# A change to a kernel

A Trainium2 kernel in Tile. Each change is traced through the code before it is run; then its result is given, and at the end why.

## The inputs

From the reference program:

~~~python
D_MODEL = 1024
BATCH = 1
SEQ = 1024
DEPTH = 2
CHUNK = 64
N_EVEN = (DEPTH + 1) // 2
N_ODD = DEPTH // 2
MIX_W = D_MODEL
A_HEADS = 8
A_HD = 64
A_W = A_HEADS * A_HD
A_DECAY_R = 32
A_AAA_R = 32
A_MV_R = 32
A_GATE_R = 96
A_COLS = 3 * A_W + A_DECAY_R + A_AAA_R + A_GATE_R
A_SPLITS = (A_W, 2 * A_W, 3 * A_W, 3 * A_W + A_DECAY_R, 3 * A_W + A_DECAY_R + A_AAA_R)
RWKV_LN_EPS = 64e-5
B_W = MIX_W - A_W
B_GROUPS = 8
B_GD = B_W // B_GROUPS
SGU_BLOCK = 128
SGU_LN_EPS = 1e-5
EVEN_COLS = A_COLS + 2 * B_W
C_HEADS = 8
C_HD = 64
C_W = C_HEADS * C_HD
D_HEADS = 4
D_HD = 128
D_W = D_HEADS * D_HD
D_CONV = 4
ODD_COLS = 4 * C_W + 4 * D_W + 2 * D_HEADS
D_FF = 2816
FFN_CONV = 3
NORM_EPS = 1e-6
kernel_name = 'hybrid_rwkv7_gmlp_hgrn2_gdn_trunk'
_first_inputs = setup_inputs
_narrow_inputs = setup_inputs
~~~

The reference program's inputs, by name, type and shape:

~~~text
x: float32 [1, 1024, 1024]
norm_mix_pre: float32 [2, 1024]
norm_mix_post: float32 [2, 1024]
norm_ffn_pre: float32 [2, 1024]
norm_ffn_post: float32 [2, 1024]
ev_w_in: float32 [1, 1024, 2720]
ev_w_out: float32 [1, 1024, 1024]
rwkv_mu: float32 [1, 1696]
rwkv_w0: float32 [1, 512]
rwkv_w_up: float32 [1, 32, 512]
rwkv_a0: float32 [1, 512]
rwkv_a_up: float32 [1, 32, 512]
rwkv_g_up: float32 [1, 96, 512]
rwkv_k_k: float32 [1, 512]
rwkv_k_a: float32 [1, 512]
rwkv_r_k: float32 [1, 8, 64]
rwkv_ln_g: float32 [1, 512]
rwkv_ln_b: float32 [1, 512]
rwkv_vres_down: float32 [0, 1024, 32]
rwkv_vres_up: float32 [0, 32, 512]
rwkv_v0: float32 [0, 512]
sgu_ln_g: float32 [1, 512]
sgu_ln_b: float32 [1, 512]
sgu_w: float32 [1, 8, 128, 128]
sgu_b: float32 [1, 8, 128]
od_w_in: float32 [1, 1024, 4104]
od_w_out: float32 [1, 1024, 1024]
hgrn_lb_logits: float32 [1, 512]
hgrn_norm_g: float32 [1, 512]
gdn_conv_w: float32 [1, 4, 1536]
gdn_a_log: float32 [1, 4]
gdn_dt_bias: float32 [1, 4]
gdn_norm_g: float32 [1, 128]
ffn_w_in: float32 [2, 1024, 5632]
ffn_conv_w: float32 [2, 3, 2816]
ffn_conv_b: float32 [2, 2816]
ffn_w_out: float32 [2, 2816, 1024]
~~~

## The kernel

This version passes the check below. Parts that the changes do not touch are left out, as marked.

~~~python
import bisect
import math
from contextlib import ExitStack
import concourse.bass as bass
import concourse.tile as tile
from concourse import bass_utils, mybir
from concourse.masks import make_identity
F32 = mybir.dt.float32
F32R = mybir.dt.float32r
AF = mybir.ActivationFunctionType
ALU = mybir.AluOpType
AX = mybir.AxisListType
PSUM = bass.MemoryType.PSUM
DRAM = bass.MemoryType.DRAM
P = 128
T = 1024
D = 1024
KT = D // P
TH = 512
NT = T // P
C = 64
NCH = TH // C
DFF = 2816
MFF = DFF // P
A_W = 512
A_COLS = 1696
KAPPA = 0.6065306597126334
I32 = mybir.dt.int32
TICK = 10.24 / 3
SAME = dict(vector=0.127, gpsimd=0.102, scalar=0.143)
EPS = 1e-6
BL = 64 * 65
TABLES = {}
# ... lines 34 to 37 left out
    def __init__(self, plan, name, eng):
        self.plan, self.name, self.eng = plan, name, eng
# ... lines 40 to 58 left out
PACE = 0.8
MARGIN = 1.0
ORDERED = ("tensor", "vector", "scalar", "gpsimd", "sync")
KEEP = ("",)
class Thread:
    def __init__(self, key, urgency, gen, kind=0):
        self.key, self.urgency, self.gen, self.kind = key, urgency, gen, kind
        self.dense = False
        self.piece, self.tiles, self.wake, self.cond, self.child, self.after = 0, 0, 0.0, None, None, ()
def family(key):
    return key[1] if key[0] == "base" else key
def fit_in(iv, t, c):
    i = len(iv)
    while i > 0 and iv[i - 1][1] > t:
        i -= 1
    while i < len(iv) and iv[i][0] < t + c:
        t = max(t, iv[i][1])
        i += 1
    iv.insert(i, (t, t + c))
    if len(iv) > 200:
        del iv[:100]
    return t
class Plan:
# ... lines 82 to 111 left out
    def touch(self, ap, n):
        for _ in range(n):
            self.access(ap, 0.0)
# ... lines 115 to 129 left out
        self.need, self.net, self.more, self.users = {}, {}, {}, {}
# ... lines 131 to 174 left out
                if out.shape[-1] <= 8 and ins[1].tensor.name.startswith("mhalf"):
# ... lines 176 to 192 left out
        def after(last):
            if last is None:
                return alone
            if last[:1] != tile[:1]:
                return alone + 0.094
            if tile:
                if last[1] != tile[1]:
                    return max(m, n) / 1200 + 0.006
                if last[2] != tile[2]:
                    return (m + n) / 1200
            return alone
        return tile, after
    def lag(self, a, b):
        if a == b:
            return 0.0
        if a == "dma":
            return 0.95
        return 0.25 if b == "tensor" else 0.2 if a == "tensor" else 0.165 if b == "gpsimd" else 0.13
    def place(self, eng, method, outs, ins, scaled=False, func=None):
        c = self.cost(eng, method, outs[0], ins, scaled)
        t = 0.0
# ... lines 214 to 229 left out
        def fit(t, c):
            i = len(iv) - 1
            while i > 0 and iv[i][0] >= t + c:
                i -= 1
            while i + 1 < len(iv) and iv[i + 1][0] < max(t, iv[i][1]) + c:
                i += 1
            return i, max(t, iv[i][1])
# ... lines 237 to 242 left out
        i, at = fit(t, c)
# ... lines 244 to 307 left out
    def safe(self, x, threads):
# ... lines 309 to 316 left out
        while wait:
            for k, (ms, y) in wait.items():
                if all(m[0] <= n for m, n in zip(ms, left)) and not any(a in wait for a in y.after) and not (
                        y.child and y.child.key in wait):
                    break
            else:
# ... lines 323 to 331 left out
    def spawn(self, key, gen):
        x = self.cur
        x.child = Thread((key, x.key), 0, gen, 1)
        self.seq += 1
        self.spawned[x.child.key] = x.key, self.seq, x.piece
        self.live.insert(self.live.index(x), x.child)
# ... lines 338 to 364 left out
class Trunk:
    kp, kahead, over, smooth = 4, 2, 1, 1
    def __init__(self, ctx, tc, a, out, past=True):
        if past is True:
            past = forecast(a)
        self.h, self.l = ([[None] * 2 for _ in range(KT)] for _ in range(2))
        self.tc, self.nc, self.a, self.out = tc, Plan(tc.nc, past, tc), a, out
        self.ctx = ctx
    def pool(self, name, bufs=1, space=None, ctx=None):
        kw = {} if space is None else {"space": space}
        return (ctx or self.ctx).enter_context(self.tc.tile_pool(name=name, bufs=bufs, **kw))
    def t(self, name, shape=(P, TH), dt=F32, tag=None):
        n = 1
        for x in shape[1:]:
            n *= x
        if tag is None:
            tag = next((g for g, size in (("S", 129), ("C", 260), ("B", 520)) if n <= size)) if n >= 100 else name
        n = self.nb.get(tag, 4)
        return self.nc.tile(self.tp.tile(list(shape), dt, tag=tag, name=name, bufs=n), tag, n)
    def bank(self, tag):
        n = self.nb[tag]
        return self.nc.tile(self.ps.tile([P, TH], F32, tag=tag, name=tag, bufs=n), tag, n)
    def pst(self):
        return self.bank("m")
    def setup(self):
# ... lines 390 to 394 left out
        self.ps = self.pool("ps", 1, PSUM)
        self.yd = [self.dp.tile([D, TH], F32, name=f"yd{i}") for i in range(2)]
        self.xd = [[self.dp.tile([D, TH], F32, name=f"xd{i}{f}") for f in range(2)] for i in range(3)]
        self.xrows = self.dp.tile([TH, D], F32, name="xrows")
        self.ident = cst.tile([P, P], F32, name="ident")
        make_identity(self.tc.nc, self.ident)
        self.mhalf = cst.tile([P, 8], F32, name="mhalf")
        nc.vector.memset(self.mhalf, -0.5)
        self.blk = cst.tile([P, P], F32, name="blk")
# ... lines 404 to 406 left out
        self.blkm = cst.tile([P, P], F32, name="blkm")
        nc.vector.tensor_scalar(out=self.blkm, in0=self.blk, scalar1=1.0 / 64, scalar2=None, op0=ALU.mult)
        self.ones = cst.tile([P, P], F32, name="ones")
        nc.vector.memset(self.ones, 1.0)
        self.sel = {1: self.ones[:, 0:1], 2: self.blk[:, 63:65]}
        self.cen = cst.tile([P, P], F32, name="cen")
        nc.vector.tensor_tensor(out=self.cen, in0=self.ident, in1=self.blkm, op=ALU.subtract)
        self.m128 = cst.tile([P, P], F32, name="m128")
# ... lines 415 to 420 left out
        self.mpair = cst.tile([P, P], F32, name="mpair")
# ... lines 422 to 424 left out
        self.eye2 = cst.tile([P, 64], F32, name="eye2")
        for b in (0, 64):
            nc.vector.tensor_copy(self.eye2[b:b + 64, :], self.ident[0:64, 0:64])
        self.lm = [cst.tile([P, 64], F32, name=f"lm{j}") for j in range(2)]
        self.ibufs, self.icount = {}, {}
        self.rst = cst.tile([P, NCH, C], F32, name="rst")
        nc.vector.memset(self.rst, 1.0)
        nc.vector.memset(self.rst[:, :, 0:1], 0.0)
        self.col = {}
        self.GT = cst.tile([P, NT, 4, 4], F32, name="GT")
        self.GE = cst.tile([P, 2, NT, 4], F32, name="GE")
        self.zl = cst.tile([P, 16], F32, name="zl")
        self.halo = cst.tile([P, 12, 3], F32, name="halo")
        self.fhalo = cst.tile([P, MFF, 2], F32, name="fhalo")
# ... lines 439 to 441 left out
        def square(name):
            return self.t(name, (64, 128))[:, 0:64]
# ... lines 444 to 463 left out
    def columns(self, part):
        nc, a, cst = self.nc, self.a, self.cst
        rows = []
        def add(names, ap):
            n = 1
            for x in ap.shape:
                n *= x
            rows.append((names, ap.rearrange("r d -> (r d)") if len(ap.shape) > 1 else ap, n // P))
# ... lines 472 to 495 left out
        for gi, g in enumerate(groups):
# ... lines 497 to 502 left out
            ct = cst.tile([P, P], F32, name=f"col{part}{gi}")
# ... lines 504 to 510 left out
        for n, c in (("hng", 0.5), ("gng", 0.5), ("w0", 0.5), ("a0", 0.5)):
            h = cst.tile([P, 8], F32, name="h" + n)
# ... lines 513 to 515 left out
        self.c1mu = cst.tile([P, 12], F32, name="c1mu")
# ... lines 517 to 519 left out
        for nb in (2, 4):
            self.ibufs[nb] = [self.dp.tile([2, 2 * nb, BL], F32, name=f"ir{nb}{i}") for i in range(4)]
# ... lines 522 to 524 left out
    def split(self, hi, lo, src):
        nc = self.nc
        nc.scalar.copy(hi, src)
        nc.vector.tensor_tensor(out=lo, in0=src, in1=hi.bitcast(F32), op=ALU.subtract)
    def wtile(self, tag, dt=F32R, nk=KT, cw=P):
        n = self.nb[tag]
        return self.nc.tile(self.wp.tile([P, nk, cw], dt, tag=tag, name=tag, bufs=n), tag, n)
# ... lines 532 to 536 left out
        def fetch():
            ks = parts[len(raws)]
            raw = self.wtile("wr", F32, len(ks), cw)
            r = r0 + ks[0] * P
            if load:
                load(raw, r, len(ks))
            else:
                nc.sync.dma_start(raw, w[r:r + len(ks) * P, c0:c0 + cw].rearrange("(k p) c -> p k c", p=P))
            raws.append(raw)
# ... lines 546 to 568 left out
    def hx(self, hf):
        return [(self.h[k][hf], self.l[k][hf]) for k in range(KT)]
    def hsplit(self, k, f, src):
        self.h[k][f], self.l[k][f] = self.t("h", dt=F32R), self.t("l", dt=F32R)
        if src is not None:
            self.split(self.h[k][f], self.l[k][f], src)
    def first_loads(self, hf):
        xss = [[self.t("xt") for q in range(2)] for i in range(4)]
        for i in range(4):
            t = hf * 4 + i
            for q in range(2):
                self.nc.sync.dma_start(xss[i][q], self.a["x"][0, t * P:(t + 1) * P, q * TH:(q + 1) * TH])
        return xss
# ... lines 582 to 608 left out
    def first_rows(self, hf, xss):
        nc = self.nc
        for k in range(KT):
            yield [xs[k // 4] for xs in xss]
            ps = self.pst()
            for i in range(4):
                nc.tensor.transpose(ps[:, i * P:(i + 1) * P], xss[i][k // 4][:, (k % 4) * P:(k % 4 + 1) * P], self.ident)
            o = self.t("xo")
            nc.scalar.copy(o, ps)
            nc.sync.dma_start(self.xd[2][hf][k * P:(k + 1) * P], o)
    def square_sum(self, s, x):
        sq = self.t("sq")
        self.nc.scalar.activation(sq, x, AF.Square)
        if s is None:
            return sq
        self.nc.vector.tensor_tensor(out=s, in0=s, in1=sq, op=ALU.add)
        return s
    def inv_rms(self, s):
        ps = yield from self.rsqrt(s, 1, 1.0 / D, EPS)
        rs = self.t("rs")
        self.nc.scalar.copy(rs, ps)
        return rs
    def turned(self, r, c):
        ps = self.pst()
        for i in range(4):
            self.nc.tensor.transpose(ps[:, i * P:(i + 1) * P], r[:, i * P:(i + 1) * P], self.ident)
        o = self.t("xo")
        self.nc.scalar.copy(o, ps)
        self.nc.sync.dma_start(self.xrows[:, c * P:(c + 1) * P].rearrange("(i p) c -> p i c", p=P),
                               o.rearrange("p (i c) -> p i c", i=4))
# ... lines 639 to 642 left out
        def load():
            c = len(xs)
            if c < KT:
                xs.append(self.t("xt"))
                nc.sync.dma_start(xs[c], xin[c * P:(c + 1) * P])
# ... lines 648 to 650 left out
        rs = yield from self.inv_rms(s)
# ... lines 652 to 666 left out
        rs = yield from self.inv_rms(s)
# ... lines 668 to 682 left out
        def load():
            c = len(xs)
            if c < KT:
                xs.append(self.t("xt"))
                nc.sync.dma_start(xs[c], self.xd[0][hf][c * P:(c + 1) * P])
# ... lines 688 to 691 left out
        rs = yield from self.inv_rms(s)
# ... lines 693 to 707 left out
    def last_rows(self, acc):
# ... lines 709 to 711 left out
        def turn(n):
            nonlocal first, banks
            if n % 4 == 0:
                banks = [self.pst() for i in range(4)]
            for i in range(4):
                nc.tensor.transpose(banks[i][:, n % 4 * P:(n % 4 + 1) * P], ya[n][:, i * P:(i + 1) * P], self.ident)
            if n == 3:
                first = [self.t("yq") for i in range(4)]
                for i in range(4):
                    nc.scalar.copy(first[i], banks[i])
# ... lines 722 to 739 left out
        yield xs, s, sq, ya[KT - 1], turn, lambda: (first, banks)
    def last_sum(self, xs, s, sq, ya, turn, parts):
        nc = self.nc
        self.nc.cur.urgency = 0
        yield [s]
        ps = self.pst()
# ... lines 746 to 756 left out
        for q, part in enumerate(parts()):
# ... lines 758 to 813 left out
        at = 0
# ... lines 815 to 845 left out
    def gelu2(self, x, tmp):
        nc = self.nc
        nc.scalar.activation(tmp, x, AF.Square)
        nc.vector.scalar_tensor_tensor(out=tmp, in0=tmp, scalar=1.0 / 0.044715, in1=x, op0=ALU.add, op1=ALU.mult)
        nc.scalar.activation(tmp, tmp, AF.Tanh, scale=0.044715 * (2.0 / math.pi) ** 0.5)
        nc.vector.scalar_tensor_tensor(out=x, in0=tmp, scalar=1.0, in1=x, op0=ALU.add, op1=ALU.mult)
    def inverse_base(self, Ap, nb, res):
        nc = self.nc
        n = 8 * nb
        PT = self.t("iPT", (P, 2, 16, 16))
        Q = PT[0:n, 0]
        nc.gpsimd.memset(Q, 0.0)
        nc.gpsimd.memset(Q.rearrange("p r c -> p (r c)")[:, 0:256:17], 1.0)
        B = self.dp.tile([2, nb, BL], F32, name=f"ib{nb}", bufs=8)
# ... lines 860 to 862 left out
        def blocks(v):
            return v.rearrange("b (k q) -> (b k) q", k=4)[:, 0:1024].rearrange("n (r c) -> n r c", c=64)[:, :, 0:16]
        yield [B]
        N = self.t("iN", (P, 16, 16))
# ... lines 867 to 878 left out
        R = self.ibufs[nb][self.icount[nb] % len(self.ibufs[nb])]
# ... lines 880 to 889 left out
    def inverse(self, Ap, R, nb):
        nc = self.nc
        W = nb * 64
        def each(fn):
            for b in range(nb):
                for r in (0, 64):
                    fn(slice(r, r + 64), b)
        def wide(t):
            return t[:, 0:W].rearrange("p (b c) -> p b c", c=64)
        Pm, Tm = R[:, 0], R[:, 1]
        for j in range(2):
            yield [Ap, Tm]
            ps = self.pst()
            pv = wide(ps)
            T0, P0 = Tm, Pm
            each(lambda s, b: nc.tensor.matmul(pv[s, b], Ap[s, b], T0[s, b], start=True, stop=True))
            U = self.t("iU", (P, nb, 64))
            nc.vector.tensor_tensor(out=U, in0=pv, in1=self.lm[j].unsqueeze(1).to_broadcast([P, nb, 64]), op=ALU.mult)
            yield [U]
            ps = self.pst()
            pp = ps[:, 0:2 * W].rearrange("p (g b c) -> p g b c", g=2, c=64)
            if j == 0:
                each(lambda s, b: nc.tensor.matmul(pp[s, 1, b], P0[s, b], U[s, b], start=True, stop=True))
            each(lambda s, b: nc.tensor.matmul(pp[s, 0, b], U[s, b], P0[s, b], start=True, stop=True))
            if j == 0:
                PT = self.t("iQ", (P, 2, nb, 64))
# ... lines 916 to 920 left out
        return Pm
    def rsqrt(self, x, heads, scale, eps):
        nc = self.nc
        n = x.shape[1] // P
        ps = self.pst()
        for i in range(n):
            nc.tensor.matmul(ps[:, i * heads:(i + 1) * heads], x[:, i * P:(i + 1) * P], self.sel[heads],
                             start=True, stop=True)
        r = self.t("rt", (P, 4))[:, 0:n * heads]
        nc.vector.tensor_scalar(out=r, in0=ps[:, 0:n * heads], scalar1=scale, scalar2=eps, op0=ALU.mult, op1=ALU.add)
        nc.gpsimd.tensor_tensor(out=r, in0=r, in1=self.mhalf[:, 0:n * heads], op=ALU.pow)
        if heads == 1:
            wide = [r[:, i:i + 1].to_broadcast([P, P]) for i in range(n)]
        else:
            rw = self.t("rw", (P, n, P))
            nc.scalar.copy(rw.rearrange("p n (h c) -> p (n h) c", h=heads),
                           r.unsqueeze(2).to_broadcast([P, n * heads, P // heads]))
            wide = [rw[:, i] for i in range(n)]
        yield wide
        ps = self.pst()
        for i in range(n):
            nc.tensor.transpose(ps[:, i * P:(i + 1) * P], wide[i], self.ident)
        return ps[:, 0:n * P]
    def sigmoid(self, out, x, bias=0.0):
        nc = self.nc
        nc.scalar.activation(out, x, AF.Tanh, scale=0.5, bias=bias)
        nc.vector.tensor_scalar(out=out, in0=out, scalar1=0.5, scalar2=0.5, op0=ALU.mult, op1=ALU.add)
    def silu2(self, out, x):
        nc = self.nc
        nc.scalar.activation(out, x, AF.Tanh, scale=0.5)
        nc.vector.scalar_tensor_tensor(out=out, in0=out, scalar=1.0, in1=x, op0=ALU.add, op1=ALU.mult)
    def shifted(self, c0, hf, mu, c1mu, rows, name, i):
        nc = self.nc
        ps = yield from self.dense(self.a["ev_w_in"][0], 0, c0, lambda: (0, hf) in self.ready and self.hx(hf), rows if rows > 64 else P)
        z = self.t(name)
        nc.scalar.activation(z[0:rows], ps[0:rows], AF.Copy, scale=c1mu)
        nc.vector.scalar_tensor_tensor(out=z[0:rows, 1:TH], in0=ps[0:rows, 0:TH - 1], scalar=mu,
                                       in1=z[0:rows, 1:TH], op0=ALU.mult, op1=ALU.add)
        last = self.zl[0:rows, i:i + 1]
# ... lines 960 to 965 left out
    def rwkv_lora(self):
        nc, a = self.nc, self.a
        self.mu2 = mu2 = self.cst.tile([P, 4], F32, name="mu2")
        nc.sync.dma_start(mu2[0:64, 0:1], a["rwkv_mu"][0, 1536:1600].unsqueeze(1))
        nc.sync.dma_start(mu2[0:96, 1:2], a["rwkv_mu"][0, 1600:1696].unsqueeze(1))
        for n, i in ((64, 0), (96, 1)):
            nc.vector.tensor_scalar(out=mu2[0:n, 2 + i:3 + i], in0=mu2[0:n, i:i + 1], scalar1=-1.0, scalar2=1.0,
                                    op0=ALU.mult, op1=ALU.add)
    def rwkv_dense(self, hf):
# ... lines 975 to 985 left out
        for j in range(4):
            yield lambda: not (j > self.started[(0, hf)] + self.ahead)
            zs = []
            for q in range(3):
                m = q * 4 + j
                z = yield from self.shifted(m * P, hf, self.col["mu"][:, m:m + 1], self.c1mu[:, m:m + 1], P, f"z{q}", m)
                zs.append(z)
            self.z[("r", hf, j)] = (zs, L1, L2, wup, gup)
    def rwkv_unit(self, j, u, NC):
        nc = self.nc
        hf, at = divmod(u * NC * C, TH)
        self.started[(0, hf)] = max(self.started[(0, hf)], j)
        zs, L1, L2, wup, gup = self.z[("r", hf, j)]
        I = NC // 2
        W = NC * C
        col = {n: self.col[n][:, j:j + 1] for n in ("k_k", "k_a", "r_k", "ln_g", "ln_b", "hw0", "ha0")}
# ... lines 1002 to 1006 left out
        ps = m()
# ... lines 1008 to 1010 left out
        ps = m()
# ... lines 1012 to 1025 left out
        nc.scalar.activation(dg, dg, AF.Exp, scale=-KAPPA)
# ... lines 1027 to 1030 left out
        nc.scalar.activation(dd, dd, AF.Exp, scale=-KAPPA)
        ep = dd
        kk = t("kk", (P, W))
        nc.scalar.activation(kk, k, AF.Square, scale=col["k_k"])
# ... lines 1035 to 1044 left out
        ps = m()
        nc.tensor.matmul(ps[:, 0:W], self.blk, rn, start=True, stop=True)
        bon = t("bon", (P, W))
        nc.vector.tensor_tensor(out=bon, in0=v, in1=ps[:, 0:W], op=ALU.mult)
        PR = t("PR", (P, I, 2, 2, C))
        QM = t("QM", (P, I, 2, 2, C))
        ep4 = ep.rearrange("p (i e) c -> p i e c", e=2)
        en4 = en.rearrange("p (i e) c -> p i e c", e=2)
        def q4(x):
            return x.rearrange("p (i e c) -> p i e c", e=2, c=C)
# ... lines 1055 to 1061 left out
        SC = [t(f"SC{h}", (P, I, 2, P)) for h in range(2)]
# ... lines 1063 to 1082 left out
        QT = t("QT", (P, I, 2, P))
# ... lines 1084 to 1089 left out
        PT = t("PT", (P, I, P))
        ps = m()
# ... lines 1092 to 1096 left out
        ST = t("ST", (P, I, 2, 2, C))
        pv = ps[:, W:2 * W].rearrange("p (i h c) -> p i h c", i=I, h=2)
# ... lines 1099 to 1102 left out
        ps = m()
# ... lines 1104 to 1109 left out
        X = t("X", (P, 2, I, C))
# ... lines 1111 to 1115 left out
        ps = m()
# ... lines 1117 to 1123 left out
        WT = t("WT", (P, I, 2, C))
        for e in range(2):
            s = slice(64 - 64 * e, 128 - 64 * e)
            ps = m()
            for i in range(I):
                for h in range(2):
                    nc.tensor.matmul(ps[64 * h:64 * h + 64, i * C:(i + 1) * C], PT[s, i, 64 * h:64 * h + 64], Pm[s, h, i],
                                     start=True, stop=True)
            nc.scalar.copy(WT[:, :, 1 - e], ps[:, 0:I * C].rearrange("p (i c) -> p i c", i=I))
        yield lambda: not (("r", j, u) not in self.st)
        state = self.st.pop(("r", j, u))
        Z = [t(f"Z{n}", (P, P)) for n in range(NC)]
# ... lines 1136 to 1138 left out
        if state is not None:
            for h in range(2):
                s = slice(64 * h, 64 * h + 64)
                nc.vector.tensor_scalar(out=Z[0][s, s], in0=state[s], scalar1=e0[s], scalar2=None, op0=ALU.mult)
        for n in range(NC):
            i, e = n // 2, n % 2
            qs = slice(64 - 64 * e, 128 - 64 * e)
            first = state is None and n == 0
            if first:
                nc.vector.tensor_copy(ST[qs, i, e], U0[qs, i])
            else:
                yield [Z[n], WT]
                pw = self.bank("m")
                nc.tensor.matmul(pw[:, 0:P], WT[:, i].rearrange("p e c -> p (e c)"), Z[n], start=True, stop=True)
                nc.vector.tensor_tensor(out=ST[qs, i, e], in0=U0[qs, i],
                                        in1=pw[qs, 0:P].rearrange("p (h c) -> p h c", h=2), op=ALU.subtract)
                Zd = t("Zd", (P, P))
                nc.scalar.activation(Zd, Z[n], AF.Copy, scale=dg[:, n])
            yield [ST]
            pz = self.bank("m")
            nc.tensor.matmul(pz[:, 0:P], QT[:, i, e], ST[:, i, e].rearrange("p h c -> p (h c)"), start=True, stop=True)
            for h in range(2):
                s = slice(64 * h, 64 * h + 64)
                zn = Z[n + 1][s, s] if n + 1 < NC else fin[s]
                if first:
                    nc.vector.tensor_scalar(out=zn, in0=pz[s, s], scalar1=dg[s, n], scalar2=None, op0=ALU.mult)
                else:
                    nc.vector.scalar_tensor_tensor(out=zn, in0=pz[s, s], scalar=dg[s, n], in1=Zd[s, s],
                                                   op0=ALU.mult, op1=ALU.add)
        self.st[("r", j, u + 1)] = fin
        py = m()
        for n in range(NC):
            for h in range(2):
                s = slice(64 * h, 64 * h + 64)
                nc.tensor.matmul(py[s, n * C:(n + 1) * C], Z[n][s, s], PR[s, n // 2, 1, 1 - n % 2], start=n == 0, stop=False)
        for n in range(NC):
            i, e = n // 2, n % 2
            for h in range(2):
                s = slice(64 * h, 64 * h + 64)
                nc.tensor.matmul(py[s, n * C:(n + 1) * C], ST[:, i, e, h], SC[h][:, i, e, C:P], start=False, stop=n == NC - 1)
        sq = t("sq", (P, W))
        nc.scalar.activation(sq, py[:, 0:W], AF.Square)
        yy = t("yc", (P, W))
        nc.vector.tensor_copy(yy, py[:, 0:W])
        yield [sq]
        rs = yield from self.rsqrt(sq, 2, 1.0 / 64, 64e-5)
        nc.vector.scalar_tensor_tensor(out=yy, in0=yy, scalar=col["ln_g"], in1=rs, op0=ALU.mult, op1=ALU.mult)
        nc.vector.scalar_tensor_tensor(out=yy, in0=yy, scalar=col["ln_b"], in1=bon, op0=ALU.add, op1=ALU.add)
        yield [yy]
        pg = m()
        nc.tensor.matmul(pg[:, 0:W], gup[0:96, cs], L2[0:96, half], start=True, stop=True)
        nc.vector.tensor_tensor(out=yy, in0=yy, in1=pg[:, 0:W], op=ALU.mult)
        nc.sync.dma_start(self.yd[hf][cs, at:at + W], yy)
        self.done[(0, hf)] += 1
    def sgu(self, hf):
        nc, a, t = self.nc, self.a, self.t
        win = a["ev_w_in"][0]
        gv = []
        for j in range(4):
            ps = yield from self.dense(win, 0, A_COLS + A_W + j * P, self.hx(hf))
            gv.append(t("gv"))
            nc.scalar.activation(gv[j], ps, AF.Gelu)
        raw = [t("wraw", (P, 4, P)) for g in range(2)]
        wT = []
        for g0 in range(2):
            nc.sync.dma_start(raw[g0], a["sgu_w"][0, 4 * g0:4 * g0 + 4].rearrange("g i j -> i g j"))
            nc.vector.memset(raw[g0][0:64, :, 64:128], 0.0)
            yield [raw[g0]]
            ps = self.pst()
            for x in range(4):
                nc.tensor.transpose(ps[:, x * P:(x + 1) * P], raw[g0][:, x, :], self.ident)
            w = t("wT", (P, 4, P))
            nc.vector.tensor_copy(w, ps.rearrange("p (g i) -> p g i", g=4))
            wT.append(w)
        bs = t("bs", (P, 4, P))
        for par in range(2):
            nc.sync.dma_start(bs[64 * par:64 * par + 64],
                              a["sgu_b"][0, par::2, :].unsqueeze(0).partition_broadcast(64))
        gb = [t("sgb") for _ in range(2)]
        nc.sync.dma_start(gb[0], a["sgu_ln_g"][0:1].partition_broadcast(P))
        nc.sync.dma_start(gb[1], a["sgu_ln_b"][0:1].partition_broadcast(P))
        for b in range(4):
            o = b * P
            yield gv
            ps = self.pst()
            for j in range(4):
                nc.tensor.transpose(ps[:, j * P:(j + 1) * P], gv[j][:, o:o + P], self.ident)
            pg = ps.rearrange("p (g c) -> p g c", c=64)
            mean = t("mean", (P, 8))
            nc.vector.tensor_reduce(out=mean, in_=pg, axis=AX.X, op=ALU.add)
            nc.vector.tensor_scalar(out=mean, in0=mean, scalar1=1.0 / 64, scalar2=None, op0=ALU.mult)
            xc = t("xc", (P, 8, 64))
            nc.vector.tensor_tensor(out=xc, in0=pg, in1=mean.unsqueeze(2).to_broadcast([P, 8, 64]), op=ALU.subtract)
            sq = t("sq", (P, 8, 64))
            nc.scalar.activation(sq, xc, AF.Square)
            var = t("var", (P, 8))
# ... lines 1235 to 1256 left out
    def hgrn_bounds(self):
        nc = self.nc
        lg = self.col["lb"]
        lb = self.cst.tile([P, 4, 4], F32, name="lbt")
# ... lines 1261 to 1289 left out
    def hgrn_unit(self, j, u, NC):
        nc, t, m = self.nc, self.t, self.pst
        I, W = NC // 2, NC * C
        hf, at = divmod(u * W, TH)
        self.started[(1, hf)] = max(self.started[(1, hf)], 2 * j + 1)
        q, f, v, gate, lf = (z[:, at:at + W] for z in self.z[("h", hf, j)])
# ... lines 1296 to 1309 left out
        nc.scalar.activation(en, dd, AF.Exp, scale=-1.0)
        nc.scalar.activation(dd, dd, AF.Exp)
        def n3(x):
            return x.rearrange("p (n c) -> p n c", c=C)
        nc.vector.tensor_tensor(out=n3(q), in0=n3(q), in1=dd, op=ALU.mult)
        K = t("K", (P, NC, C))
        nc.vector.scalar_tensor_tensor(out=K, in0=n3(f), scalar=1.0, in1=en, op0=ALU.subtract, op1=ALU.mult, reverse0=True)
        Q = n3(q)
        yield [K, q]
        ps = m()
        for i in range(I):
            nc.tensor.transpose(ps[:, i * P:(i + 1) * P], K[:, 2 * i:2 * i + 2].rearrange("p n c -> p (n c)"), self.ident)
        for i in range(I):
            nc.tensor.transpose(ps[:, W + i * P:W + (i + 1) * P], v[:, i * P:(i + 1) * P], self.ident)
        KV = t("KV", (P, 2, I, 2, C))
        nc.scalar.copy(KV, ps[:, 0:2 * W].rearrange("p (g i h c) -> p g i h c", g=2, i=I, h=2))
        KT_, VT = KV[:, 0], KV[:, 1]
        SC, pss = [], [m(), m()]
        for i in range(I):
            pr = slice(2 * i, 2 * i + 2)
            for h in range(2):
                s = slice(64 * h, 64 * h + 64)
                nc.tensor.matmul(pss[h][:, i * P:(i + 1) * P], K[s, pr].rearrange("p n c -> p (n c)"), Q[s, pr], start=True, stop=True)
        for h in range(2):
            sc = t(f"SC{h}", (P, I, P))
            nc.vector.tensor_tensor(out=sc, in0=pss[h][:, 0:W].rearrange("p (i c) -> p i c", i=I),
                                    in1=self.mpair.unsqueeze(1).to_broadcast([P, I, P]), op=ALU.mult)
            SC.append(sc)
        yield [KV]
        add = t("add", (P, C, NC))
        for e in range(2):
            s = slice(64 * e, 64 * e + 64)
            ps = m()
            for i in range(I):
                for h in range(2):
                    nc.tensor.matmul(ps[64 * h:64 * h + 64, i * C:(i + 1) * C], KT_[s, i, h], VT[s, i, h], start=True, stop=True)
            nc.vector.tensor_tensor(out=add.rearrange("p c (i e) -> p c i e", e=2)[:, :, :, e],
                                    in0=ps[:, 0:I * C].rearrange("p (i c) -> p c i", i=I),
                                    in1=dg[:, e::2, 0].unsqueeze(1).to_broadcast([P, C, I]), op=ALU.mult)
        d0 = t("d0", (P, C, NC))
        nc.gpsimd.tensor_copy(d0, dg[:, :, 0].unsqueeze(1).to_broadcast([P, C, NC]))
        nc.gpsimd.memset(d0[:, :, 0:1], 0.0)
        yield lambda: not (("h", j, u) not in self.st)
        state = self.st.pop(("h", j, u))
        S0 = None
        if state is not None:
            S0 = t("S0", (P, C))
            nc.vector.tensor_scalar(out=S0, in0=state, scalar1=e0, scalar2=None, op0=ALU.mult)
            nc.vector.scalar_tensor_tensor(out=add[:, :, 0], in0=S0, scalar=dg[:, 0], in1=add[:, :, 0],
                                           op0=ALU.mult, op1=ALU.add)
        R = t("R", (P, C, NC))
        nc.vector.tensor_tensor_scan(out=R.rearrange("p c n -> p (c n)"), data0=d0.rearrange("p c n -> p (c n)"),
                                     data1=add.rearrange("p c n -> p (c n)"), initial=0.0, op0=ALU.mult, op1=ALU.add)
        fin = t("hfin", (P, C))
        nc.gpsimd.tensor_copy(fin, R[:, :, NC - 1])
        self.st[("h", j, u + 1)] = fin
        yield [R, SC[1]]
        py = m()
        for i in range(I):
            for h in range(2):
                nc.tensor.matmul(py[64 * h:64 * h + 64, i * P:(i + 1) * P], VT[:, i, h], SC[h][:, i], start=i == 0, stop=False)
        for n in range(0 if S0 is not None else 1, NC):
            for h in range(2):
                s = slice(64 * h, 64 * h + 64)
                nc.tensor.matmul(py[s, n * C:(n + 1) * C], R[s, :, n - 1] if n else S0[s], Q[s, n], start=False, stop=n == NC - 1)
        yy = t("yy", (P, W))
        nc.vector.tensor_copy(yy, py[:, 0:W])
        sq = t("sq", (P, W))
        nc.scalar.activation(sq, py[:, 0:W], AF.Square)
        yield [sq]
        rs = yield from self.rsqrt(sq, 2, 1.0 / 64, 4 * EPS)
        nc.vector.scalar_tensor_tensor(out=yy, in0=yy, scalar=self.col["hhng"][:, j:j + 1], in1=rs, op0=ALU.mult, op1=ALU.mult)
        nc.vector.tensor_tensor(out=yy, in0=yy, in1=gate, op=ALU.mult)
        nc.sync.dma_start(self.yd[hf][j * P:(j + 1) * P, at:at + W], yy)
        self.done[(1, hf)] += 1
    def gdn_gates(self, hf):
        nc, a, GT = self.nc, self.a, self.GT
        win = a["od_w_in"][0]
        if hf == 0:
            self.rows = self.dp.tile([8, T], F32, name="rows")
            self.par = par = self.cst.tile([P, 3], F32, name="gpar")
            nc.sync.dma_start(par[32:36, 0:1], a["gdn_a_log"][0].unsqueeze(1))
            nc.sync.dma_start(par[32:36, 1:2], a["gdn_dt_bias"][0].unsqueeze(1))
            nc.scalar.activation(par[32:36, 2:3], par[32:36, 0:1], AF.Exp)
            nc.vector.tensor_scalar(out=par[32:36, 2:3], in0=par[32:36, 2:3], scalar1=-1.0, scalar2=None, op0=ALU.mult)
        rows, par = self.rows, self.par
        def load(raw, r, nk):
            nc.gpsimd.memset(raw, 0.0)
            for o, c0 in ((0, 8 * A_W), (32, 8 * A_W + 4)):
                nc.sync.dma_start(raw[:, :, o:o + 4], win[r:r + nk * P, c0:c0 + 4].rearrange("(k p) c -> p k c", p=P))
        RB, xa, tm = (self.t(n) for n in ("RB", "xa", "tm"))
        nc.gpsimd.memset(RB, 0.0)
        A = slice(32, 36)
        ps = yield from self.dense(win, 0, 0, self.hx(hf), load=load)
        self.sigmoid(RB[0:4], ps[0:4])
        nc.scalar.activation(xa[A], ps[A], AF.Identity, bias=par[A, 1:2])
        nc.vector.scalar_tensor_tensor(out=tm[A], in0=xa[A], scalar=-1.0, in1=xa[A], op0=ALU.mult, op1=ALU.min)
        nc.scalar.activation(tm[A], tm[A], AF.Exp)
        nc.scalar.activation(tm[A], tm[A], AF.Ln, bias=1.0)
        nc.vector.scalar_tensor_tensor(out=tm[A], in0=xa[A], scalar=0.0, in1=tm[A], op0=ALU.max, op1=ALU.add)
        nc.vector.tensor_scalar(out=tm[A], in0=tm[A], scalar1=par[A, 2:3], scalar2=None, op0=ALU.mult)
        rst = self.rst.rearrange("p n c -> p (n c)")
        nc.vector.tensor_tensor_scan(out=RB[A], data0=rst[A], data1=tm[A], initial=0.0, op0=ALU.mult, op1=ALU.add)
        s = slice(hf * TH, (hf + 1) * TH)
        nc.sync.dma_start(rows[0:4, s], RB[0:4])
        nc.sync.dma_start(rows[4:8, s], RB[A])
        nc.scalar.activation(tm[0:4], RB[A], AF.Exp)
        nc.vector.tensor_tensor(out=RB[64:68], in0=tm[0:4], in1=RB[0:4], op=ALU.mult)
        g3 = RB[A].rearrange("p (n c) -> p n c", c=C)
        nc.vector.tensor_tensor(out=xa[A].rearrange("p (n c) -> p n c", c=C),
                                in0=g3[:, :, C - 1:C].to_broadcast([4, NCH, C]), in1=g3, op=ALU.subtract)
        nc.scalar.activation(RB[96:100], xa[A], AF.Exp)
        yield [RB]
        ps = self.pst()
        for x in range(4):
            nc.tensor.transpose(ps[:, x * P:(x + 1) * P], RB[:, x * P:(x + 1) * P], self.ident)
        nc.vector.tensor_copy(GT[:, hf * 4:hf * 4 + 4], ps.rearrange("p (x g r) -> p x g r", x=4, g=4)[:, :, :, 0:4])
        for e in range(2):
            nc.vector.tensor_scalar(out=self.GE[:, e, hf * 4:hf * 4 + 4], in0=GT[:, hf * 4:hf * 4 + 4, 3],
                                    scalar1=self.blk[:, 64 * e:64 * e + 1], scalar2=None, op0=ALU.mult)
        nc.vector.tensor_scalar(out=GT[:, hf * 4:hf * 4 + 4, 0], in0=GT[:, hf * 4:hf * 4 + 4, 0], scalar1=0.5, scalar2=None,
                                op0=ALU.mult)
# ... lines 1432 to 1450 left out
    def gdn_conv(self, m, hf, ps):
# ... lines 1452 to 1466 left out
        return s
    def gdn_unit_norm(self, z, scale):
        nc = self.nc
        sq = self.t("sq")
        nc.scalar.activation(sq, z, AF.Square)
        yield [sq]
        rs = yield from self.rsqrt(sq, 1, 1.0, 4 * EPS)
        nc.vector.scalar_tensor_tensor(out=z, in0=z, scalar=scale, in1=rs, op0=ALU.mult, op1=ALU.mult)
    def gdn_unit(self, h, u, NC):
        nc, t, m = self.nc, self.t, self.pst
        I, W = NC // 2, NC * C
        hf, at = divmod(u * W, TH)
        self.started[(1, hf)] = max(self.started[(1, hf)], 2 * h)
        q, k, v, zz, bb, gc = (z[:, at:at + W] for z in self.z[("g", hf, h)])
        GT = self.GT
        tt = slice(I * u, I * u + I)
        def n3(x):
            return x.rearrange("p (n c) -> p n c", c=C)
        gc4 = gc.rearrange("p (i e c) -> p i e c", e=2, c=C)
        E = t("E", (P, I, C))
# ... lines 1487 to 1500 left out
        KQ = t("KQ", (P, NC, 2, C))
        nc.vector.tensor_tensor(out=KQ[:, :, 0], in0=n3(k), in1=n3(bb), op=ALU.mult)
        nc.gpsimd.tensor_copy(KQ[:, :, 1], n3(q))
        qe = eg
        nc.vector.tensor_tensor(out=qe, in0=q, in1=eg, op=ALU.mult)
        yield [KQ]
        ps = m()
# ... lines 1508 to 1514 left out
        SC = t("SC", (P, I, P))
# ... lines 1516 to 1523 left out
        def sc(g):
            return (GT[:, tt, g, h] if g < 4 else self.GE[:, g - 4, tt, h]).unsqueeze(2).to_broadcast([P, I, P])
        ps = m()
# ... lines 1527 to 1538 left out
        ps = m()
        for i in range(I):
            for s in (slice(0, 64), slice(64, 128)):
                nc.tensor.matmul(ps[s, i * P:(i + 1) * P], Pm[s, i], Vb[s, i], start=True, stop=True)
        U0 = t("U0", (P, I, P))
        nc.scalar.copy(U0, ps[:, 0:W].rearrange("p (i c) -> p i c", i=I))
        WT = t("WT", (P, I, 2, C))
        pss = [m(), m()]
        for i in range(I):
            for e in range(2):
                s = slice(64 * e, 64 * e + 64)
                nc.tensor.matmul(pss[e][:, i * C:(i + 1) * C], Kb[s, i], Pm[s, i], start=True, stop=True)
        for e in range(2):
            nc.scalar.copy(WT[:, :, e], pss[e][:, 0:I * C].rearrange("p (i c) -> p i c", i=I))
# ... lines 1553 to 1557 left out
        S = [state]
        Vn = t("Vn", (P, I, P))
        nc.gpsimd.memset(Vn, 0.0)
        for n in range(NC):
            i, e = n // 2, n % 2
            s = slice(64 * e, 64 * e + 64)
            yield [S[n], WT]
            pw = self.bank("m")
            nc.tensor.matmul(pw[:, 0:P], WT[:, i].rearrange("p e c -> p (e c)"), S[n], start=True, stop=True)
            nc.vector.tensor_tensor(out=Vn[s, i], in0=U0[s, i], in1=pw[s, 0:P], op=ALU.subtract)
            yield [Vn]
            pz = self.bank("m")
            nc.tensor.matmul(pz[:, 0:P], Kd[e][:, i], Vn[:, i], start=True, stop=True)
            sn = t("Sn", (P, P)) if n + 1 < NC else self.t("gst", (P, P), tag="gst")
            nc.vector.scalar_tensor_tensor(out=sn, in0=S[n], scalar=egl[:, n:n + 1], in1=pz[:, 0:P],
                                           op0=ALU.mult, op1=ALU.add)
            S.append(sn)
        self.st[("g", h, u + 1)] = S[NC]
        py = m()
        for i in range(I):
            nc.tensor.matmul(py[:, i * P:(i + 1) * P], Vn[:, i], SC[:, i], start=True, stop=False)
            for n in (2 * i, 2 * i + 1):
                nc.tensor.matmul(py[:, n * C:(n + 1) * C], S[n], n3(qe)[:, n], start=False, stop=n % 2 == 1)
        yy = t("yy", (P, W))
        nc.vector.tensor_copy(yy, py[:, 0:W])
        sq = t("sq", (P, W))
        nc.scalar.activation(sq, py[:, 0:W], AF.Square)
        yield [sq]
        rs = yield from self.rsqrt(sq, 1, 1.0 / P, EPS)
        nc.vector.scalar_tensor_tensor(out=yy, in0=yy, scalar=self.col["hgng"], in1=rs, op0=ALU.mult, op1=ALU.mult)
        nc.vector.tensor_tensor(out=yy, in0=yy, in1=zz, op=ALU.mult)
        nc.sync.dma_start(self.yd[hf][A_W + h * P:A_W + (h + 1) * P, at:at + W], yy)
        self.done[(1, hf)] += 1
    def mixers(self):
        for l in range(2):
            for hf in range(2):
                if l:
                    yield lambda: (l, hf) in self.ready
                else:
                    yield lambda: hasattr(self, "mu2")
                if l == 0:
                    self.units += [self.unit("r", hf, j, hf * 2 + u) for j in range(4) for u in range(2)]
                    yield from self.rwkv_dense(hf)
                    self.ready.add(f"d0{hf}")
                else:
                    if hf == 0:
                        self.hgrn_bounds()
                    yield from self.gdn_gates(hf)
                    for j in range(4):
                        self.units += [self.unit(n, hf, j, hf * 2 + u) for n in "gh" for u in range(2)]
                    for j in range(4):
                        for i, f in enumerate((self.gdn_dense, self.hgrn_dense)):
                            yield lambda: 2 * j + i <= self.started[(1, hf)] + self.ahead
                            yield from f(hf, j)
    def unit(self, kind, hf, j, u):
        f = dict(r=self.rwkv_unit, g=self.gdn_unit, h=self.hgrn_unit)[kind]
        x = Thread((kind, j, u), self.urg["unit"], f(j, u, 4))
        x.cond = lambda: (kind, hf, j) in self.z
        x.after = [(kind, j, u - 1)]
        return x
    def start(self, hf):
        if hf == 0:
            self.columns(0)
        self.xss[hf] = xs = self.first_loads(hf)
        if hf == 0:
            self.rwkv_lora()
        yield from self.first_norm(hf, xs)
        self.ready.add((0, hf))
        if hf == 0:
            self.masks()
            self.columns(1)
    def rows(self, hf):
        yield from self.first_rows(hf, self.xss[hf])
        self.ready.add(("x", hf))
    def run(self):
# ... lines 1633 to 1642 left out
        def add(kind, l, hf, gen, cond):
            x = Thread((kind, l, hf), self.urg[kind], gen, 2 if kind == "mixers" else 1)
            x.cond = cond
            threads.append(x)
# ... lines 1647 to 1660 left out
        for c in self.nc.order.values():
            c.sort(key=lambda k: k[:2])
            for (_, _, a, _), (_, _, b, name) in zip(c, c[1:]):
                if name.startswith(KEEP):
                    self.tc.add_manual_dep(b, a.name, mybir.DependencyInfo(mybir.DependencyClass.NoSync,
# ... lines 1666 to 1668 left out
def forecast(a):
    import concourse.bacc as bacc
    nc = bacc.Bacc("TRN2", target_bir_lowering=False, num_devices=1)
    b = {n: nc.dram_tensor(n, a[n].shape, F32, kind="ExternalInput").ap() for n in _INS}
    out = nc.dram_tensor("out", (1, T, D), F32, kind="ExternalOutput").ap()
    try:
        with tile.TileContext(nc) as tc, ExitStack() as ctx:
            trunk = Trunk(ctx, tc, b, out[0], past=None)
            trunk.run()
            raise Traced
    except Traced:
        return trunk.nc.digest()
_INS = ["x", "norm_mix_pre", "norm_mix_post", "norm_ffn_pre", "norm_ffn_post", "ev_w_in", "ev_w_out", "rwkv_mu",
# ... lines 1682 to 1685 left out
def kernel(**inputs):
# ... lines 1687 to 1691 left out
    for name in _INS:
        x = np.ascontiguousarray(inputs[name])
        arrays[f"in_{name}"] = x
        aps[name] = nc.dram_tensor(f"in_{name}", x.shape, mybir.dt.from_np(x.dtype), kind="ExternalInput").ap()
    out = nc.dram_tensor("out_0_dram", (1, T, D), F32, kind="ExternalOutput").ap()
# ... lines 1697 to 1701 left out
~~~

## The check

Each version is built for the chip and then run in the instruction-level simulator with its race detector on. The run must end, and the outputs must be finite and agree with the reference within bounds. A version can fail by a data race, a semaphore race, a deadlock, NaN or inf, wrong values, a read of memory that it has not written, or a refusal by the build. The simulator fills memory that was never written with NaN and refuses most reads of bytes that still belong to an earlier tile. Tile gives a tile its slot at its first write; tiles of one tag take their slots in the order in which the code first writes them, while other ready work may be reordered; a deadlock over slots is found when the kernel is built. The race detector takes semaphore waits and drains, with what follows from them, as order. Queue order serves between TensorE's matmuls and transposes, except in the row-tile case below; on another engine it does not order a compute instruction's write after an earlier compute instruction's read, whatever the distance. It also counts as data races, when nothing orders them, two engines on one PSUM bank and 32-partition quadrant, reads included; two matmuls from different row tiles of one tiling mode into one bank and quadrant; and two Pool instructions in which different Q7 cores both read or both write the same 16 partitions, the cores being counted from each operand's start partition. A wait on an engine's compute instruction covers its earlier compute instructions. Most reads of SBUF or PSUM bytes last written under another tensor's name are refused, padding included.

## Change 1, to the kernel above

~~~diff
--- before.py
+++ after.py
@@ -941,6 +941,22 @@
         for i in range(n):
             nc.tensor.transpose(ps[:, i * P:(i + 1) * P], wide[i], self.ident)
         return ps[:, 0:n * P]
+    def normed_rows(self, py, W, n, scale, eps):
+        nc = self.nc
+        sq = self.t("sq", (P, W))
+        nc.scalar.activation(sq, py[:, 0:W], AF.Square)
+        r = self.t("rt", (P, 4))[:, 0:n]
+        nc.vector.tensor_reduce(out=r, in_=sq.rearrange("p (n c) -> p n c", n=n), op=ALU.add, axis=AX.X)
+        nc.vector.tensor_scalar(out=r, in0=r, scalar1=scale, scalar2=eps, op0=ALU.mult, op1=ALU.add)
+        nc.gpsimd.tensor_tensor(out=r, in0=r, in1=self.mhalf[:, 0:n], op=ALU.pow)
+        yt = self.t("yt", (P, W))
+        nc.vector.tensor_tensor(out=yt.rearrange("p (n c) -> p n c", n=n), in0=py[:, 0:W].rearrange("p (n c) -> p n c", n=n),
+                                in1=r.unsqueeze(2).to_broadcast([P, n, W // n]), op=ALU.mult)
+        yield [yt]
+        ps = self.pst()
+        for i in range(W // P):
+            nc.tensor.transpose(ps[:, i * P:(i + 1) * P], yt[:, i * P:(i + 1) * P], self.ident)
+        return ps[:, 0:W]
     def sigmoid(self, out, x, bias=0.0):
         nc = self.nc
         nc.scalar.activation(out, x, AF.Tanh, scale=0.5, bias=bias)
@@ -1167,23 +1183,21 @@
                                                    op0=ALU.mult, op1=ALU.add)
         self.st[("r", j, u + 1)] = fin
         py = m()
+        pv = py[:, 0:W].rearrange("p (i h c) -> p i h c", i=I, h=2)
         for n in range(NC):
+            ts = slice(64 * (n % 2), 64 * (n % 2) + 64)
             for h in range(2):
                 s = slice(64 * h, 64 * h + 64)
-                nc.tensor.matmul(py[s, n * C:(n + 1) * C], Z[n][s, s], PR[s, n // 2, 1, 1 - n % 2], start=n == 0, stop=False)
+                nc.tensor.matmul(pv[ts, n // 2, h], PR[s, n // 2, 1, 1 - n % 2], Z[n][s, s], start=n < 2 and h == 0, stop=False)
         for n in range(NC):
             i, e = n // 2, n % 2
+            ts = slice(64 * e, 64 * e + 64)
             for h in range(2):
-                s = slice(64 * h, 64 * h + 64)
-                nc.tensor.matmul(py[s, n * C:(n + 1) * C], ST[:, i, e, h], SC[h][:, i, e, C:P], start=False, stop=n == NC - 1)
-        sq = t("sq", (P, W))
-        nc.scalar.activation(sq, py[:, 0:W], AF.Square)
-        yy = t("yc", (P, W))
-        nc.vector.tensor_copy(yy, py[:, 0:W])
-        yield [sq]
-        rs = yield from self.rsqrt(sq, 2, 1.0 / 64, 64e-5)
-        nc.vector.scalar_tensor_tensor(out=yy, in0=yy, scalar=col["ln_g"], in1=rs, op0=ALU.mult, op1=ALU.mult)
-        nc.vector.scalar_tensor_tensor(out=yy, in0=yy, scalar=col["ln_b"], in1=bon, op0=ALU.add, op1=ALU.add)
+                nc.tensor.matmul(pv[ts, i, h], SC[h][:, i, e, C:P], ST[:, i, e, h], start=False, stop=n >= NC - 2 and h == 1)
+        ps = yield from self.normed_rows(py, W, 2 * I, 1.0 / 64, 64e-5)
+        yy = t("yy", (P, W))
+        nc.scalar.activation(yy, ps, AF.Identity, scale=col["ln_g"], bias=col["ln_b"])
+        nc.vector.tensor_tensor(out=yy, in0=yy, in1=bon, op=ALU.add)
         yield [yy]
         pg = m()
         nc.tensor.matmul(pg[:, 0:W], gup[0:96, cs], L2[0:96, half], start=True, stop=True)
@@ -1365,21 +1379,19 @@
         self.st[("h", j, u + 1)] = fin
         yield [R, SC[1]]
         py = m()
+        pv = py[:, 0:W].rearrange("p (i h c) -> p i h c", i=I, h=2)
         for i in range(I):
             for h in range(2):
-                nc.tensor.matmul(py[64 * h:64 * h + 64, i * P:(i + 1) * P], VT[:, i, h], SC[h][:, i], start=i == 0, stop=False)
+                nc.tensor.matmul(pv[:, i, h], SC[h][:, i], VT[:, i, h], start=i == 0 and h == 0, stop=False)
         for n in range(0 if S0 is not None else 1, NC):
+            ts = slice(64 * (n % 2), 64 * (n % 2) + 64)
             for h in range(2):
                 s = slice(64 * h, 64 * h + 64)
-                nc.tensor.matmul(py[s, n * C:(n + 1) * C], R[s, :, n - 1] if n else S0[s], Q[s, n], start=False, stop=n == NC - 1)
+                nc.tensor.matmul(pv[ts, n // 2, h], Q[s, n], R[s, :, n - 1] if n else S0[s], start=False,
+                                 stop=n >= NC - 2 and h == 1)
+        ps = yield from self.normed_rows(py, W, 2 * I, 1.0 / 64, 4 * EPS)
         yy = t("yy", (P, W))
-        nc.vector.tensor_copy(yy, py[:, 0:W])
-        sq = t("sq", (P, W))
-        nc.scalar.activation(sq, py[:, 0:W], AF.Square)
-        yield [sq]
-        rs = yield from self.rsqrt(sq, 2, 1.0 / 64, 4 * EPS)
-        nc.vector.scalar_tensor_tensor(out=yy, in0=yy, scalar=self.col["hhng"][:, j:j + 1], in1=rs, op0=ALU.mult, op1=ALU.mult)
-        nc.vector.tensor_tensor(out=yy, in0=yy, in1=gate, op=ALU.mult)
+        nc.vector.scalar_tensor_tensor(out=yy, in0=ps, scalar=self.col["hhng"][:, j:j + 1], in1=gate, op0=ALU.mult, op1=ALU.mult)
         nc.sync.dma_start(self.yd[hf][j * P:(j + 1) * P, at:at + W], yy)
         self.done[(1, hf)] += 1
     def gdn_gates(self, hf):
@@ -1575,17 +1587,13 @@
         self.st[("g", h, u + 1)] = S[NC]
         py = m()
         for i in range(I):
-            nc.tensor.matmul(py[:, i * P:(i + 1) * P], Vn[:, i], SC[:, i], start=True, stop=False)
-            for n in (2 * i, 2 * i + 1):
-                nc.tensor.matmul(py[:, n * C:(n + 1) * C], S[n], n3(qe)[:, n], start=False, stop=n % 2 == 1)
+            nc.tensor.matmul(py[:, i * P:(i + 1) * P], SC[:, i], Vn[:, i], start=i == 0, stop=False)
+        for n in range(NC):
+            i, ts = n // 2, slice(64 * (n % 2), 64 * (n % 2) + 64)
+            nc.tensor.matmul(py[ts, i * P:(i + 1) * P], n3(qe)[:, n], S[n], start=False, stop=n >= NC - 2)
+        ps = yield from self.normed_rows(py, W, I, 1.0 / P, EPS)
         yy = t("yy", (P, W))
-        nc.vector.tensor_copy(yy, py[:, 0:W])
-        sq = t("sq", (P, W))
-        nc.scalar.activation(sq, py[:, 0:W], AF.Square)
-        yield [sq]
-        rs = yield from self.rsqrt(sq, 1, 1.0 / P, EPS)
-        nc.vector.scalar_tensor_tensor(out=yy, in0=yy, scalar=self.col["hgng"], in1=rs, op0=ALU.mult, op1=ALU.mult)
-        nc.vector.tensor_tensor(out=yy, in0=yy, in1=zz, op=ALU.mult)
+        nc.vector.scalar_tensor_tensor(out=yy, in0=ps, scalar=self.col["hgng"], in1=zz, op0=ALU.mult, op1=ALU.mult)
         nc.sync.dma_start(self.yd[hf][A_W + h * P:A_W + (h + 1) * P, at:at + W], yy)
         self.done[(1, hf)] += 1
     def mixers(self):
~~~

### Trace

**Step 1. The hunks.**
- Hunk 1 adds `normed_rows`: ScalarE Square from `py` into `sq`, VectorE reduce and scale into `r` (tile "rt"), Pool `pow`, VectorE multiply of `py` into a new tile `yt`, a yield, then transposes into a new bank of tag "m".
- Hunk 2 (`rwkv_unit`) swaps stationary and moving operands. Outputs go to `pv[ts, n // 2, h]`, the `start`/`stop` flags change, the `yc` copy and `rsqrt` are removed, and a ScalarE Identity with pointer scale and bias is added.
- Hunk 3 (`hgrn_unit`) makes the same swap into `pv`, with new flags and one `scalar_tensor_tensor`.
- Hunk 4 (`gdn_unit`) makes the same swap, splits the loop in two and sets `start=i == 0`.

**Step 2. Numbers.** `f(j, u, 4)` gives NC = 4, I = 2, W = 256. `py` is `[P, TH]` fp32, which is one 2 KiB bank. `pv[:, i, h]` covers columns i·128 + h·64 up to 63 further on. `ts` is partitions 0-63 (quadrants 0, 1) for even n and 64-127 (quadrants 2, 3) for odd n.

**Step 3. Hunk 2, first loop: which tile does each matmul use?** The Trainium skill, "TensorE: Matmul & The Clock Gate", says the row tile follows the start partition of `lhsT`/`rhs` and the column tile follows the start partition of the output. Both operands, `PR[s, ...]` and `Z[n][s, s]`, have K = 64 and start at 64h. M is 64.
- n=0, h=0: row tile 0, partitions 0-63, columns 0-63.
- n=0, h=1: row tile 64, partitions 0-63, columns 64-127.
- n=1, h=0: row tile 0, partitions 64-127, columns 0-63.
- n=1, h=1: row tile 64, partitions 64-127, columns 64-127.
- n=2, h=0 and h=1: rows 0 and 64, partitions 0-63, columns 128-191 and 192-255.
- n=3, h=1: row tile 64, partitions 64-127, columns 192-255.

In the old code the output was `py[s, ...]`, so row tile 0 wrote only quadrants 0-1 and row tile 64 wrote only quadrants 2-3. Now the first two matmuls are both 64×64 tiles, from row tiles 0 and 64, and both write quadrants 0-1 of one bank.

**Step 4. Does anything order that pair?** The two are issued back to back, with no yield and no instruction of another engine between them. The Trainium skill, "PSUM — Partial Sum Buffer", says different row tiles must not reach one bank at the same time, that software must synchronise them, and that disjoint columns of one bank and quadrant still collide. The check states that queue order does not serve between two matmuls from different row tiles of one tiling mode into one bank and quadrant. Tile gives two TensorE instructions queue order only. The second matmul may wait on producers of `PR` or `Z`, but those were written before the first matmul and cannot cover it. The printed code avoids this pattern elsewhere: `hgrn_unit` takes `pss = [m(), m()]` and writes `pss[h]` from operands `K[s, pr]`, and the `WT` loop takes a fresh bank per `e`. `Plan.place` and `run` are partly left out; the printed manual edge is `NoSync`, which orders issue and adds no semaphore. The pair is unordered in every rwkv unit.

**Step 5. Hunk 2, written bits.** `start=n < 2 and h == 0` is true at (0,0), which clears quadrants 0-1, and at (1,0), which clears quadrants 2-3. Every other first-loop matmul lands on fresh columns with clear bits and overwrites. The second loop, `SC[h][:, i, e, C:P]` against `ST[:, i, e, h]`, has K = 128 and M = 64, writes the same `pv[ts, i, h]` and adds. All 128 partitions × 256 columns are written before the Square reads them. The result is the transpose of the old product, tokens on partitions and channels along the row.

**Step 6. Hunk 3.** The first loop has K = 128, M = 128 and N = 64. The only `start` is at i=0, h=0 and clears all four quadrants; the three others overwrite columns 64-255. The second loop takes `Q[s, n]` and `R[s, :, n - 1]` or `S0[s]`, K = 64, starting at 64h, into `pv[ts, n // 2, h]`. With no state it begins at n=1: h=0 is row tile 0 into partitions 64-127, columns 0-63, and h=1 is row tile 64 into partitions 64-127, columns 64-127. With state, n=0 does the same on partitions 0-63. The collision of step 3 recurs here, in layer 1.

**Step 7. Hunk 4.** `SC[:, i]`, `Vn[:, i]`, `n3(qe)[:, n]` and `S[n]` all span 128 partitions from partition 0, so there is a single row tile. At i=0 the bank is cleared and columns 0-127 are written; i=1 overwrites columns 128-255. Then n=0 adds to partitions 0-63 of columns 0-127, and n=3 adds to partitions 64-127 of columns 128-255. Chunk n = 2i + e matches token partitions 64e. Queue order suffices for these matmuls.

**Step 8. `normed_rows` values and operands.** For rwkv and hgrn, n = 4 groups of 64 columns, one per (i, h), give a sum per token and head, scaled by 1/64. For gdn, n = 2 groups of 128 are scaled by 1/128. `r` is `[:, 0:n]` of a `(P, 4)` tile and is written by the reduce before any read; `mhalf` has 8 columns. The Pool `pow` has SBUF operands only, all starting at partition 0. The multiply has one PSUM input. Transposing `yt[:, i*128:(i+1)*128]` puts (h, c) on partitions and tokens in order along the row, so `ln_g`, `ln_b`, `hhng` and `hgng` apply per partition again. In rwkv, `ln_g`·normalised + `ln_b` + `bon` equals the old two-step result.

**Step 9. Two engines on `py`.** ScalarE reads it for `sq`. The VectorE read needs `r`, which descends from `sq` through the reduce and the `pow`, so semaphores order the two reads. The new `ps` is read by one engine only.

**Step 10. Slots.** `sq`, `yt` and `yy` have 256 elements and fall in tag "C", as `yc` did. `sq` is dead once reduced, and `rw` is gone from these paths. `py` was last read before the yield and is now also last read before the yield, by the `yt` multiply. One "m" bank follows the yield, where `rsqrt` took one before and one after. The counts in `self.nb` and the logic of `safe` are left out, so the slot total cannot be formed; the printed demand does not grow.

**Step 11. Weighing.** Shapes, operands, written bits and values hold in all four hunks. The row-tile collision is fixed in the instruction stream and does not depend on the schedule. It should be met first in layer 0, at the first rwkv unit's matmuls n=0, h=0 and h=1 into quadrants 0-1 of `py`, ahead of the same fault in `hgrn_unit`. The expected outcome is a data race report.

Verdict before the run: it fails with a data race (chance of passing: 6 in 100).

### Result

The version failed with a data race.

~~~text
PsumBankConflict: PSUM bank conflict (core 0): PE WRITE(m_2184) and the earlier PE WRITE(m_2184) both use PSUM bank 2, partitions 0-31, and nothing orders them: the earlier instruction is PE instruction #854 and engine PE is only synchronized with PE instructions through #836. PSUM collision: two Tensor Engine matmuls from different row tiles (stationary operands at SBUF partitions 0 and 64, tiling mode 64x64) write the same PSUM bank quadrant (partitions 0-63 and 0-63) without ordering. The PE array runs different row tiles of one tiling mode concurrently; on trn2 this is NRT error 1004 (PSUM_COLLISION) at 4 or more fp32 columns per matmul and silently wrong sums at 1-2 columns.
Prior Instruction I-2185 :  PE Matmult out=[dt.float32@m_2184_set:[[512, 64], [1, 64]]] in=[dt.float32@Z0_1977_set:[[128, 64], [1, 64]], dt.float32@PR_1060_set+192:[[512, 64], [1, 64]]] start_tensor_calc=True stop_tensor_calc=False tile_size=(64, 64) tile_position=(0, 0) 
Current Instruction I-2186 :  PE Matmult out=[dt.float32@m_2184_set+64:[[512, 64], [1, 64]]] in=[dt.float32@Z0_1977_set+8256:[[128, 64], [1, 64]], dt.float32@PR_1060_set+32960:[[512, 64], [1, 64]]] start_tensor_calc=False stop_tensor_calc=False tile_size=(64, 64) tile_position=(64, 0) 
~~~

## Trying a fix

Steps 3 and 4 found this fault: I-2185 and I-2186 are n=0, h=0 and h=1, row tiles 0 and 64, sharing partitions 0-63 of bank `m_2184`. Rwkv needs one row tile through block-diagonal `Z[n]`; step 6's hgrn pair needs separate banks per head.

~~~diff
--- before.py
+++ after.py
@@ -942,8 +942,10 @@
             nc.tensor.transpose(ps[:, i * P:(i + 1) * P], wide[i], self.ident)
         return ps[:, 0:n * P]
-    def normed_rows(self, py, W, n, scale, eps):
-        nc = self.nc
+    def normed_rows(self, parts, W, n, scale, eps):
+        nc, H = self.nc, len(parts)
         sq = self.t("sq", (P, W))
-        nc.scalar.activation(sq, py[:, 0:W], AF.Square)
+        sv = sq.rearrange("p (i h c) -> p i h c", h=H, c=W // n)
+        for h, y in enumerate(parts):
+            nc.scalar.activation(sv[:, :, h], y, AF.Square)
         r = self.t("rt", (P, 4))[:, 0:n]
         nc.vector.tensor_reduce(out=r, in_=sq.rearrange("p (n c) -> p n c", n=n), op=ALU.add, axis=AX.X)
@@ -951,6 +953,8 @@
         nc.gpsimd.tensor_tensor(out=r, in0=r, in1=self.mhalf[:, 0:n], op=ALU.pow)
         yt = self.t("yt", (P, W))
-        nc.vector.tensor_tensor(out=yt.rearrange("p (n c) -> p n c", n=n), in0=py[:, 0:W].rearrange("p (n c) -> p n c", n=n),
-                                in1=r.unsqueeze(2).to_broadcast([P, n, W // n]), op=ALU.mult)
+        yv = yt.rearrange("p (i h c) -> p i h c", h=H, c=W // n)
+        for h, y in enumerate(parts):
+            nc.vector.tensor_tensor(out=yv[:, :, h], in0=y,
+                                    in1=r[:, h::H].unsqueeze(2).to_broadcast([P, n // H, W // n]), op=ALU.mult)
         yield [yt]
         ps = self.pst()
@@ -1187,7 +1191,5 @@
         for n in range(NC):
             ts = slice(64 * (n % 2), 64 * (n % 2) + 64)
-            for h in range(2):
-                s = slice(64 * h, 64 * h + 64)
-                nc.tensor.matmul(pv[ts, n // 2, h], PR[s, n // 2, 1, 1 - n % 2], Z[n][s, s], start=n < 2 and h == 0, stop=False)
+            nc.tensor.matmul(py[ts, n // 2 * P:(n // 2 + 1) * P], PR[:, n // 2, 1, 1 - n % 2], Z[n], start=n < 2, stop=False)
         for n in range(NC):
             i, e = n // 2, n % 2
@@ -1195,5 +1197,5 @@
             for h in range(2):
                 nc.tensor.matmul(pv[ts, i, h], SC[h][:, i, e, C:P], ST[:, i, e, h], start=False, stop=n >= NC - 2 and h == 1)
-        ps = yield from self.normed_rows(py, W, 2 * I, 1.0 / 64, 64e-5)
+        ps = yield from self.normed_rows([py[:, 0:W].rearrange("p (n c) -> p n c", c=C)], W, 2 * I, 1.0 / 64, 64e-5)
         yy = t("yy", (P, W))
         nc.scalar.activation(yy, ps, AF.Identity, scale=col["ln_g"], bias=col["ln_b"])
@@ -1379,16 +1381,16 @@
         self.st[("h", j, u + 1)] = fin
         yield [R, SC[1]]
-        py = m()
-        pv = py[:, 0:W].rearrange("p (i h c) -> p i h c", i=I, h=2)
+        py = [m(), m()]
+        pv = [y[:, 0:I * C].rearrange("p (i c) -> p i c", i=I) for y in py]
         for i in range(I):
             for h in range(2):
-                nc.tensor.matmul(pv[:, i, h], SC[h][:, i], VT[:, i, h], start=i == 0 and h == 0, stop=False)
+                nc.tensor.matmul(pv[h][:, i], SC[h][:, i], VT[:, i, h], start=i == 0, stop=False)
         for n in range(0 if S0 is not None else 1, NC):
             ts = slice(64 * (n % 2), 64 * (n % 2) + 64)
             for h in range(2):
                 s = slice(64 * h, 64 * h + 64)
-                nc.tensor.matmul(pv[ts, n // 2, h], Q[s, n], R[s, :, n - 1] if n else S0[s], start=False,
-                                 stop=n >= NC - 2 and h == 1)
-        ps = yield from self.normed_rows(py, W, 2 * I, 1.0 / 64, 4 * EPS)
+                nc.tensor.matmul(pv[h][ts, n // 2], Q[s, n], R[s, :, n - 1] if n else S0[s], start=False,
+                                 stop=n >= NC - 2)
+        ps = yield from self.normed_rows(pv, W, 2 * I, 1.0 / 64, 4 * EPS)
         yy = t("yy", (P, W))
         nc.vector.scalar_tensor_tensor(out=yy, in0=ps, scalar=self.col["hhng"][:, j:j + 1], in1=gate, op0=ALU.mult, op1=ALU.mult)
@@ -1592,5 +1594,5 @@
             i, ts = n // 2, slice(64 * (n % 2), 64 * (n % 2) + 64)
             nc.tensor.matmul(py[ts, i * P:(i + 1) * P], n3(qe)[:, n], S[n], start=False, stop=n >= NC - 2)
-        ps = yield from self.normed_rows(py, W, I, 1.0 / P, EPS)
+        ps = yield from self.normed_rows([py[:, 0:W].rearrange("p (n c) -> p n c", c=P)], W, I, 1.0 / P, EPS)
         yy = t("yy", (P, W))
         nc.vector.scalar_tensor_tensor(out=yy, in0=ps, scalar=self.col["hgng"], in1=zz, op0=ALU.mult, op1=ALU.mult)
~~~

The rwkv matmuls into `py` all span rows 0-127, and each hgrn bank receives only one 64-row tile, so no colliding pair remains. The rwkv cure needs zero off-diagonal blocks in every `Z[n]`, including `Z[0]` without a state; their initialisation is left out, though the `pw` matmul makes zeros likely. The hgrn unit holds one more "m" bank, as `pss` already does. These risks look modest, so a pass is expected. Chance of passing: 83 in 100.

The patched version passed the check.

The pass confirms that no unordered pair is left, that the values agree, and so that the left-out writer of `Z[n]`, at which the try guessed, leaves zeros off the diagonal; the patched version was not run on a chip. The patch cures the fault in `rwkv_unit` by using one row tile and in `hgrn_unit` by keeping row tiles apart, not by a wait between the matmuls. It gives up one more "m" bank in `hgrn_unit`. "Rwkv needs one row tile" is too strong: a bank per head, as in `hgrn_unit`, would also separate the row tiles.

## Why change 1 failed

The Trainium skill, "PSUM — Partial Sum Buffer", gives the rule, and the message agrees: different row tiles of one tiling mode writing one bank and quadrant raise error 1004 at 4 or more fp32 columns. These write 64, so a chip would be harmed too. Before the change the output was `py[s, ...]`, whose partitions followed the operands' `s`, so each 64-row tile had its own quadrants.

The trace in hindsight. Steps 3 and 4 decided the forecast and hold. Step 4 rested partly on left-out lines of `Plan` and `run`; the message settles that they add no wait between the two matmuls.

Step 10 is wrong for `gdn_unit` about `rw`: `rsqrt` with `heads == 1` wrote no `rw`; that unit took two tag "C" tiles there (`yy`, `sq`) and now takes three (`sq`, `yt`, `yy`). Its count of tiles grows by one, but no two of the three are live together, so the demand does not grow. Step 10 also rested on the left-out `self.nb` and `safe`; the build found no deadlock over slots, nor did it in the patched version with one more "m" bank in `hgrn_unit`.

The collision of step 6 was not reported, since the run stopped in `rwkv_unit`; the patch removed it untested. The value claims of steps 5 to 8 were not compared in the failing version. The patched version, which keeps the token-major layout and the arithmetic of `normed_rows`, agreed with the reference.

To carry over. When a change swaps a matmul's operands or moves its PSUM output, list for each matmul with K of 64 or less the operands' start partition and the output's bank and quadrants. Two row tiles of one tiling mode that share a bank and quadrant collide even on disjoint columns, unless a wait or an explicit drain separates them.
